# Retimed attention and retention tasks inside the mixer's cooperative schedule

A Trainium2 kernel in Tile, reviewed for correctness before it was run.

## The reference

~~~python
import math
import jax, jax.numpy as jnp
from jax import lax
import numpy as np
D_MODEL = 1024
BATCH = 1
SEQ = 512
DEPTH = 2
HEAD_DIM = 64
ATTN_Q_HEADS = D_MODEL // (2 * HEAD_DIM)
ATTN_KV_HEADS = max(1, ATTN_Q_HEADS // 4)
RET_HEADS = D_MODEL // (2 * HEAD_DIM)
ATTN_WIDTH = ATTN_Q_HEADS * HEAD_DIM
KV_WIDTH = ATTN_KV_HEADS * HEAD_DIM
RET_WIDTH = RET_HEADS * HEAD_DIM
MIX_WIDTH = ATTN_WIDTH + RET_WIDTH
IN_SPLITS = (ATTN_WIDTH,
             ATTN_WIDTH + KV_WIDTH,
             ATTN_WIDTH + 2 * KV_WIDTH,
             ATTN_WIDTH + 2 * KV_WIDTH + RET_WIDTH,
             ATTN_WIDTH + 2 * KV_WIDTH + 2 * RET_WIDTH,
             ATTN_WIDTH + 2 * KV_WIDTH + 3 * RET_WIDTH)
IN_WIDTH = ATTN_WIDTH + 2 * KV_WIDTH + 4 * RET_WIDTH
WINDOW = 128
ATTN_BLOCK = 128
RET_CHUNK = 128
ROPE_THETA = 10000.0
RET_THETA = 10000.0
D_FF = ((8 * D_MODEL // 3 + 127) // 128) * 128
LN_EPS = 1e-5
GN_EPS = 1e-6
DEEPNORM_ALPHA = (2 * DEPTH) ** 0.25
DEEPNORM_BETA = (8 * DEPTH) ** -0.25
kernel_name = "hybrid_swa_sink_retention_macaron_deepnorm"
def layer_norm(x, g, b):
    xf = x.astype(jnp.float32)
    mu = jnp.mean(xf, axis=-1, keepdims=True)
    var = jnp.mean(jnp.square(xf - mu), axis=-1, keepdims=True)
    return ((xf - mu) * lax.rsqrt(var + LN_EPS)).astype(x.dtype) * g + b
def swiglu_ffn(x, w_gu, w_down):
    a, u = jnp.split(x @ w_gu, 2, axis=-1)
    return (jax.nn.silu(a) * u) @ w_down
def rope_tables(seq):
    pos = jnp.arange(seq, dtype=jnp.float32)
    inv_freq = ROPE_THETA ** (-jnp.arange(0, HEAD_DIM, 2, dtype=jnp.float32) / HEAD_DIM)
    ang = pos[:, None] * inv_freq[None, :]
    return jnp.cos(ang), jnp.sin(ang)
def retention_rotation_tables(seq):
    pos = jnp.arange(seq, dtype=jnp.float32)
    ang_freq = 1.0 / (RET_THETA ** jnp.linspace(0.0, 1.0, HEAD_DIM // 2, dtype=jnp.float32))
    ang = pos[:, None] * ang_freq[None, :]
    return jnp.cos(ang), jnp.sin(ang)
def apply_rope(x, cos, sin):
    c = cos[:, None, :].astype(x.dtype)
    s = sin[:, None, :].astype(x.dtype)
    x1, x2 = jnp.split(x, 2, axis=-1)
    return jnp.concatenate([x1 * c - x2 * s, x2 * c + x1 * s], axis=-1)
def apply_pair_rotation(x, cos, sin):
    c = cos[:, None, :].astype(x.dtype)
    s = sin[:, None, :].astype(x.dtype)
    xe = x[..., 0::2]
    xo = x[..., 1::2]
    return jnp.stack([xe * c - xo * s, xo * c + xe * s], axis=-1).reshape(x.shape)
def sliding_window_sink_attention(q, k, v, sinks):
    B, S, Hq, D = q.shape
    Hkv = k.shape[2]
    G = Hq // Hkv
    C = ATTN_BLOCK
    N = S // C
    qb = (q * (HEAD_DIM ** -0.5)).reshape(B, N, C, Hkv, G, D)
    def with_prev_block(t):
        tb = t.reshape(B, N, C, Hkv, D)
        prev = jnp.pad(tb, ((0, 0), (1, 0), (0, 0), (0, 0), (0, 0)))[:, :-1]
        return jnp.concatenate([prev, tb], axis=2)
    kk = with_prev_block(k)
    vv = with_prev_block(v)
    s = jnp.einsum('bnqhgd,bnkhd->bnhgqk', qb, kk).astype(jnp.float32)
    q_idx = jnp.arange(C)[:, None]
    k_rel = jnp.arange(2 * C)[None, :] - C
    rel = q_idx - k_rel
    band = (rel >= 0) & (rel < WINDOW)
    valid = (jnp.arange(N)[:, None] * C + k_rel) >= 0
    mask = band[None, :, :] & valid[:, None, :]
    s = jnp.where(mask[None, :, None, None, :, :], s, -jnp.inf)
    sink = sinks.astype(jnp.float32).reshape(Hkv, G)[None, None, :, :, None, None]
    m = jnp.maximum(jnp.max(s, axis=-1, keepdims=True), sink)
    p = jnp.exp(s - m)
    denom = jnp.sum(p, axis=-1, keepdims=True) + jnp.exp(sink - m)
    o = jnp.einsum('bnhgqk,bnkhd->bnqhgd', (p / denom).astype(v.dtype), vv)
    return o.reshape(B, S, Hq * D)
def multiscale_retention(q, k, v, gate):
    B, S, H, D = q.shape
    C = RET_CHUNK
    N = S // C
    log_gamma = jnp.log1p(-jnp.exp2(-5.0 - jnp.arange(H, dtype=jnp.float32)))
    idx = jnp.arange(C, dtype=jnp.float32)
    diff = idx[:, None] - idx[None, :]
    decay = jnp.where(diff[None] >= 0,
                      jnp.exp(jnp.maximum(diff, 0.0)[None] * log_gamma[:, None, None]), 0.0)
    w_k = jnp.exp((C - 1.0 - idx)[None, :] * log_gamma[:, None])
    w_q = jnp.exp((idx + 1.0)[None, :] * log_gamma[:, None])
    g_chunk = jnp.exp(C * log_gamma)
    qc = q.reshape(B, N, C, H, D)
    kc = k.reshape(B, N, C, H, D)
    vc = v.reshape(B, N, C, H, D)
    scores = jnp.einsum('bnihd,bnjhd->bnhij', qc, kc) * decay
    intra = jnp.einsum('bnhij,bnjhe->bnihe', scores, vc)
    kv = jnp.einsum('bnjhd,hj,bnjhe->bnhde', kc, w_k, vc)
    def step(state, kv_n):
        return state * g_chunk[None, :, None, None] + kv_n, state
    init = jnp.zeros((B, H, D, D), dtype=kv.dtype)
    _, states = lax.scan(step, init, jnp.moveaxis(kv, 1, 0))
    states = jnp.moveaxis(states, 0, 1)
    cross = jnp.einsum('bnihd,hi,bnhde->bnihe', qc, w_q, states)
    o = (intra + cross).reshape(B, S, H, D).astype(jnp.float32)
    mu = jnp.mean(o, axis=-1, keepdims=True)
    var = jnp.mean(jnp.square(o - mu), axis=-1, keepdims=True)
    o = ((o - mu) * lax.rsqrt(var + GN_EPS)).reshape(B, S, H * D).astype(gate.dtype)
    return jax.nn.silu(gate) * o
def hybrid_mixer(x, w_in, w_out, sinks, rope_cos, rope_sin, ret_cos, ret_sin):
    B, S, _ = x.shape
    h = x @ w_in
    qa, ka, va, qr, kr, vr, gr = jnp.split(h, IN_SPLITS, axis=-1)
    qa = apply_rope(qa.reshape(B, S, ATTN_Q_HEADS, HEAD_DIM), rope_cos, rope_sin)
    ka = apply_rope(ka.reshape(B, S, ATTN_KV_HEADS, HEAD_DIM), rope_cos, rope_sin)
    va = va.reshape(B, S, ATTN_KV_HEADS, HEAD_DIM)
    y_attn = sliding_window_sink_attention(qa, ka, va, sinks)
    qr = apply_pair_rotation(qr.reshape(B, S, RET_HEADS, HEAD_DIM), ret_cos, ret_sin)
    kr = apply_pair_rotation(kr.reshape(B, S, RET_HEADS, HEAD_DIM), ret_cos, ret_sin) * (HEAD_DIM ** -0.5)
    y_ret = multiscale_retention(qr, kr, vr.reshape(B, S, RET_HEADS, HEAD_DIM), gr)
    return jnp.concatenate([y_attn, y_ret], axis=-1) @ w_out
def setup_inputs(seed: int = 0) -> dict:
    key = jax.random.key(seed)
    ks = jax.random.split(key, 16)
    f32 = jnp.float32
    x = jax.random.normal(ks[0], (BATCH, SEQ, D_MODEL), f32)
    col_scale = jnp.concatenate([
        jnp.ones((ATTN_WIDTH + KV_WIDTH,), f32),
        jnp.full((KV_WIDTH,), DEEPNORM_BETA, f32),
        jnp.ones((2 * RET_WIDTH,), f32),
        jnp.full((RET_WIDTH,), DEEPNORM_BETA, f32),
        jnp.ones((RET_WIDTH,), f32)])
    w_in = jax.random.normal(ks[1], (DEPTH, D_MODEL, IN_WIDTH), f32) * (D_MODEL ** -0.5) * col_scale
    w_out = jax.random.normal(ks[2], (DEPTH, MIX_WIDTH, D_MODEL), f32) * (MIX_WIDTH ** -0.5) * DEEPNORM_BETA
    attn_sinks = 0.5 * jax.random.normal(ks[3], (DEPTH, ATTN_Q_HEADS), f32)
    ffn1_w_gu = jax.random.normal(ks[4], (DEPTH, D_MODEL, 2 * D_FF), f32) * (D_MODEL ** -0.5) * DEEPNORM_BETA
    ffn1_w_down = jax.random.normal(ks[5], (DEPTH, D_FF, D_MODEL), f32) * (D_FF ** -0.5) * DEEPNORM_BETA
    ffn2_w_gu = jax.random.normal(ks[6], (DEPTH, D_MODEL, 2 * D_FF), f32) * (D_MODEL ** -0.5) * DEEPNORM_BETA
    ffn2_w_down = jax.random.normal(ks[7], (DEPTH, D_FF, D_MODEL), f32) * (D_FF ** -0.5) * DEEPNORM_BETA
    ln1_g = 1.0 + 0.02 * jax.random.normal(ks[8], (DEPTH, D_MODEL), f32)
    ln1_b = 0.02 * jax.random.normal(ks[9], (DEPTH, D_MODEL), f32)
    ln2_g = 1.0 + 0.02 * jax.random.normal(ks[10], (DEPTH, D_MODEL), f32)
    ln2_b = 0.02 * jax.random.normal(ks[11], (DEPTH, D_MODEL), f32)
    ln3_g = 1.0 + 0.02 * jax.random.normal(ks[12], (DEPTH, D_MODEL), f32)
    ln3_b = 0.02 * jax.random.normal(ks[13], (DEPTH, D_MODEL), f32)
    return {"x": x, "w_in": w_in, "w_out": w_out, "attn_sinks": attn_sinks,
            "ffn1_w_gu": ffn1_w_gu, "ffn1_w_down": ffn1_w_down,
            "ffn2_w_gu": ffn2_w_gu, "ffn2_w_down": ffn2_w_down,
            "ln1_g": ln1_g, "ln1_b": ln1_b, "ln2_g": ln2_g, "ln2_b": ln2_b,
            "ln3_g": ln3_g, "ln3_b": ln3_b}
def reference(x, w_in, w_out, attn_sinks, ffn1_w_gu, ffn1_w_down, ffn2_w_gu, ffn2_w_down,
              ln1_g, ln1_b, ln2_g, ln2_b, ln3_g, ln3_b):
    S = x.shape[1]
    rope_cos, rope_sin = rope_tables(S)
    ret_cos, ret_sin = retention_rotation_tables(S)
    for l in range(DEPTH):
        x = layer_norm(DEEPNORM_ALPHA * x + 0.5 * swiglu_ffn(x, ffn1_w_gu[l], ffn1_w_down[l]),
                       ln1_g[l], ln1_b[l])
        x = layer_norm(DEEPNORM_ALPHA * x + hybrid_mixer(x, w_in[l], w_out[l], attn_sinks[l],
                                                         rope_cos, rope_sin, ret_cos, ret_sin),
                       ln2_g[l], ln2_b[l])
        x = layer_norm(DEEPNORM_ALPHA * x + 0.5 * swiglu_ffn(x, ffn2_w_gu[l], ffn2_w_down[l]),
                       ln3_g[l], ln3_b[l])
    return x
_drawn_inputs = setup_inputs
def setup_inputs(seed=0):
    import zlib
    import numpy as np
    out = dict(_drawn_inputs(seed))
    spreads = {}
    factors = {}
    for name, (base, spread) in spreads.items():
        noise = np.random.default_rng([zlib.crc32(name.encode()), seed]).standard_normal(out[name].shape)
        drawn = base * np.exp(spread * noise) if base else spread * noise
        out[name] = __import__('jax').numpy.asarray(drawn.astype(out[name].dtype))
    for name, factor in factors.items():
        out[name] = (out[name] * factor).astype(out[name].dtype)
    return out
~~~

## The kernel before

This version passed the check below.

Parts that the change does not touch are left out, as marked.

~~~python
import math
from contextlib import ExitStack
import concourse.bass as bass
from concourse import mybir
from concourse.masks import make_identity
F32 = mybir.dt.float32
F32R = mybir.dt.float32r
AF = mybir.ActivationFunctionType
ALU = mybir.AluOpType
AX = mybir.AxisListType
PSUM = bass.MemoryType.PSUM
DEPTH = 2
SEQ = 512
D = 1024
DFF = 2816
P = 128
KC = D // P
NFP = DFF // 256
NF = DFF // P
NT = SEQ // P
HD = 64
ALPHA = (2 * DEPTH) ** 0.25
LN_EPS = 1e-5
GN_EPS = 1e-6
SCALE = HD ** -0.5
TAIL = 2
FIRSTKEY = (0, 0)
GROUPS = 5
HALF = 2 * GROUPS
FIRST = 2 * HALF
PAIRS = [(m, min(4, HALF - m)) for m in range(0, HALF, 4)]
UBUFS = 6
AHEAD = 8
LOOK = 6
DELAY = (5, 5, 9, 9)
STEPS = ((4, 2, 2), (3, 2, 3), (3, 3, 2), (3, 2, 2))
QA, KA, VA, QR, KR, VR, GR = 0, 512, 640, 768, 1280, 1792, 2304
SYNC = mybir.DependencyInfo(mybir.DependencyClass.Sync, mybir.DependencyReason.DATA)
NOSYNC = mybir.DependencyInfo(mybir.DependencyClass.NoSync, mybir.DependencyReason.DATA)
class Weights:
    def __init__(self, T, items):
        self.T, self.items = T, items
        self.emitted = self.taken = self.out = 0
        self.ready = []
        self.raws = {}
        self.last = {raw: i for i, (raw, _, _, _) in enumerate(items)}
    def pump(self, most=None):
        while self.emitted < len(self.items) and self.emitted < self.taken + LOOK:
            if most is not None and self.emitted >= most:
                return
            raw, load, pool, cut = self.items[self.emitted]
            if pool is None and self.out >= UBUFS:
                return
            if raw is not None:
                self.load(raw, load)
            if pool is None:
                self.out += 1
                hi, lo = self.T.units()
            else:
                hi, lo = pool()
            self.ready.append(cut(self.raws.get(raw), hi, lo))
            self.emitted += 1
            held = sum(self.last[r] >= self.emitted for r in self.raws)
            for r2, l2, _, _ in self.items[self.emitted : self.emitted + AHEAD]:
                if held == 2:
                    break
                if r2 is not None and r2 not in self.raws:
                    self.load(r2, l2)
                    held += 1
    def load(self, raw, fn):
        if raw not in self.raws:
            self.raws[raw] = fn()
    def take(self):
        self.out += 1
        return self.T.units()
    def get(self):
        self.pump()
        self.taken += 1
        return self.ready.pop(0)
    def done(self, n=1):
        self.out -= n
        self.pump()
class Trunk:
    def __init__(self, tc, ctx):
        self.tc, self.nc = tc, tc.nc
        self.n = 0
        self.now = 0
        self.pin = True
        self.tasks = []
        self.later = []
        self.pace = None
        self.full = None
        self.powers = {}
        self.halves = 2
        nc = self.nc
        self.base = ctx.enter_context(tc.tile_pool(name="base", bufs=1))
        self.rawp = ctx.enter_context(tc.tile_pool(name="rawp", bufs=2))
        self.near = ctx.enter_context(tc.tile_pool(name="near", bufs=1))
        nc.gpsimd.memset(self.near.tile([P, 16], F32, name="apart"), 0.0)
        self.unit = ctx.enter_context(tc.tile_pool(name="unit", bufs=UBUFS))
        self.small = ctx.enter_context(tc.tile_pool(name="small", bufs=3))
        self.psum = ctx.enter_context(tc.tile_pool(name="psum", bufs=8, space=PSUM))
        nc.gpsimd.memset(self.small.tile([P, 8], F32, tag="behind", name="behind", bufs=1), 0.0)
        self.ident = self.base.tile([P, P], F32, name="ident")
        make_identity(nc, self.ident)
        self.mhalf = self.base.tile([P, 8], F32, name="mhalf")
        nc.vector.memset(self.mhalf, -0.5)
        self.stats = [self.base.tile([P, 2, 8], F32, name=f"st{i}") for i in range(3)]
        self.norms = 0
        self.xh = self.base.tile([P, KC, SEQ], F32R, name="xh")
        self.xl = self.base.tile([P, KC, SEQ], F32R, name="xl")
        self.Y = self.base.tile([P, NT, D], F32, name="Y")
    def spawn(self, gen, delay=0):
        task = [self.now + delay, gen]
        self.tasks.append(task)
        return task
    def run(self, task):
        w = next(task[1], None)
        if w is None:
            self.tasks.remove(task)
            return False
        task[0] = self.now + w
        return True
    def step(self):
        self.now += 1
        for task in list(self.tasks):
            while task in self.tasks and task[0] <= self.now:
                self.run(task)
    def finish(self, tasks):
        for task in tasks:
            while task in self.tasks:
                self.run(task)
    def nm(self, s):
        self.n += 1
        return f"{s}_{self.n}"
    def ps(self):
        return self.psum.tile([P, 512], F32, tag="ps", name=self.nm("ps"))
    def raw(self):
        return self.rawp.tile([P, 2048], F32, tag="raw", name=self.nm("raw"))
    def units(self, pool=None, tag="u", bufs=None):
        pool = pool or self.unit
        kw = {} if bufs is None else {"bufs": bufs}
        hi = pool.tile([P, 1024], F32R, tag=tag + "h", name=self.nm("uh"), **kw)
        lo = pool.tile([P, 1024], F32R, tag=tag + "l", name=self.nm("ul"), **kw)
        return hi, lo
# ... lines 146 to 151 left out
    def fetch(self, dst, src):
        ins = self.nc.sync.dma_start(dst, src)
        if self.pace is not None:
            self.tc.add_manual_dep(ins.ins, self.pace.ins.name, SYNC, reason="the queues are for the sums first")
# ... lines 156 to 161 left out
    def chain(self, ins, prev):
        if prev is not None:
            self.tc.add_manual_dep(ins.ins, prev.ins.name, NOSYNC, reason="bank order")
        return ins
    def cols_item(self, w, c0, key):
        def load():
            v = self.raw().rearrange("p (k c) -> p k c", k=KC)
            src = w[:, c0 : c0 + 256].rearrange("(k p) c -> p k c", p=P)
            if self.later is not None:
                self.later.append(lambda: self.nc.sync.dma_start(v[:, :, P:], src[:, :, P:]))
                for k0 in range(0, KC, KC // (1 if self.later[1:] else 2)):
                    k1 = k0 + KC // (1 if self.later[1:] else 2)
# ... lines 174 to 204 left out
    def heads_item(self, w, cp, key):
        def load():
            v = self.raw().rearrange("p (k v e) -> p k v e", k=KC, v=2)
            for kv in range(2):
                c0 = QA + kv * 256 + cp * P
                self.nc.sync.dma_start(v[:, :, kv, :], w[:, c0 : c0 + P].rearrange("(k p) c -> p k c", p=P))
            return v
        def cut(c):
# ... lines 213 to 230 left out
    def rows_item(self, w, r0, key, pools, heads=False):
        def load():
            v = self.raw().rearrange("p (c n) -> p c n", c=2)
            if heads:
                for kv in range(2):
                    q0 = kv * 256 + r0 // 2
                    self.nc.sync.dma_start(v[kv * HD : (kv + 1) * HD],
                                           w[q0 : q0 + P, :].rearrange("(c p) n -> p c n", p=HD))
            else:
# ... lines 240 to 247 left out
    def seven_items(self, a, u):
# ... lines 249 to 258 left out
        def s12(q):
            def go(v, hi, lo):
                s = sums[q] = self.spool.tile([P, 4, KC // 2, P], F32, tag="S", name=self.nm("S"), bufs=2)
# ... lines 262 to 298 left out
    def down_items(self, w, key, tail):
        R = {}
# ... lines 301 to 304 left out
        def begin(i, m, place, go):
            def f(*args):
# ... lines 307 to 309 left out
                R[i, m] = pool.tile([P, n, 512], F32, tag=tag, name=self.nm("R"), bufs=2)
# ... lines 311 to 352 left out
    def mix_items(self, w_in, w_out, key):
        items = self.cols_item(w_in, KA, (key, "kv"))
        for cp in range(2):
            items += self.heads_item(w_in, cp, (key, "q", cp))
# ... lines 357 to 367 left out
    def proj(self, out, u, t0, t1):
        hv, lv = u
        for k in range(KC):
            self.mm3(out, (hv[:, k, :], lv[:, k, :]),
                     (self.xh[:, k, t0:t1], self.xl[:, k, t0:t1]), k == 0, k == KC - 1)
            if k == KC - 1 or (k == KC // 2 - 1 and t1 - t0 == SEQ):
                yield
    def lead(self, out, u):
        for _ in range(8):
# ... lines 377 to 411 left out
    def y_to_xT(self, t):
        self.to_xT(self.Y[:, t, :512], t, 0)
        self.to_xT(self.Y[:, t, 512:], t, 4)
        yield 0
    def load_ln(self, pool, g, b, tag="ln", bufs=None):
        kw = {} if bufs is None else {"bufs": bufs}
        gb = pool.tile([P, 2, D], F32, tag=tag, name=self.nm("ln"), **kw)
# ... lines 419 to 421 left out
    def norm(self, t, halves, gb, out=None, delay=4, scale=(ALPHA, ALPHA)):
# ... lines 423 to 432 left out
        mv = self.small.tile([P, 3], F32, tag="mv", name=self.nm("mv"))
# ... lines 434 to 436 left out
        rs = self.small.tile([P, 1], F32, tag="rs", name=self.nm("rs"))
# ... lines 438 to 445 left out
        if out is None:
            self.pend.append(self.spawn(self.y_to_xT(t), delay))
    def tail_units(self):
        return self.units(self.fpool, "tl", TAIL)
    def ffn(self, g_, b, out=None):
        nc, tc, W = self.nc, self.tc, self.W
        with ExitStack() as ctx:
            hpool = ctx.enter_context(tc.tile_pool(name=self.nm("ffnh"), bufs=1))
            self.spool = ctx.enter_context(tc.tile_pool(name=self.nm("ffns"), bufs=1))
            gctx = ExitStack()
            gp = self.gpool = gctx.enter_context(tc.tile_pool(name=self.nm("ffng"), bufs=1))
            hT = hpool.tile([P, NF, SEQ], F32, name=self.nm("hT"))
            H = KC // 2
            Th = gp.tile([P, 4, H, 256], F32R, name=self.nm("Th"))
            Tl = gp.tile([P, 4, H, 256], F32R, name=self.nm("Tl"))
            x = hT[:, NF - KC :, :]
            B = [[x[:, i * H : (i + 1) * H, j * 256 : (j + 1) * 256] for j in range(2)] for i in range(2)]
            spare = hT[:, NF - KC - H : NF - KC, :256]
            def whole(i):
# ... lines 465 to 467 left out
                tc.add_manual_dep(ins.ins, self.powers[2 + i].ins.name, NOSYNC, reason="the norm first")
# ... lines 469 to 471 left out
            def sums_of_x():
                if not self.powers:
                    for i, j in ((0, 0), (1, 0), (0, 1), (1, 1)):
                        add(i, j)
                        yield 1
                nc.vector.tensor_sub(B[0][0], B[0][1], B[0][0])
                self.split(Th[:, 0], Tl[:, 0], B[0][0])
                nc.vector.tensor_sub(spare, B[1][1], B[0][0])
                self.split(Th[:, 2], Tl[:, 2], spare)
                yield 1
                nc.vector.tensor_sub(B[0][1], B[1][1], B[0][1])
                self.split(Th[:, 1], Tl[:, 1], B[0][1])
                yield 2
                nc.vector.tensor_sub(B[1][0], B[1][0], spare)
                self.split(Th[:, 3], Tl[:, 3], B[1][0])
                yield 1
            def product(out, u, ui, b, new=True):
                for k in range(H):
# ... lines 490 to 496 left out
            def glu7(fp):
                A, B, C, Q = [], [], [], []
                for m in range(2):
                    A.append(self.ps())
                    B.append(self.ps())
                    Q.append(gp.tile([P, 3, 256], F32, tag="Q", name=self.nm("Q"), bufs=4))
                    u = W.get()
# ... lines 504 to 510 left out
                    nc.vector.tensor_add(Q[m][:, 0], Q[m][:, 0], B[m][:, :256])
                    yield
                us = W.get()
                u22 = W.get()
                for m in range(2):
                    C.append(self.ps())
                    u = W.get() if m else us
                    product(C[m], u, 0, T1)
# ... lines 519 to 533 left out
                s21 = gp.tile([P, 256], F32, tag="s21", name=self.nm("s21"), bufs=2)
# ... lines 535 to 543 left out
            def gate(f, a, u, t0, t1):
                sa = gp.tile([P, 768], F32, tag="Q", name=self.nm("Q"), bufs=4)
# ... lines 546 to 553 left out
            def entry():
# ... lines 555 to 567 left out
                self.full = None
                xs = self.spawn(sums_of_x(), 0)
                self.run(xs)
                for c in range(2):
# ... lines 572 to 576 left out
            def first_entry():
# ... lines 578 to 582 left out
                for t0 in (0, 256):
# ... lines 584 to 587 left out
                    if not t0:
                        self.finish(self.pend[2:])
                        xs = self.spawn(sums_of_x(), 1)
                    more.append(self.ps())
                    self.projs(more[-1][:, :256], us[4], t0, t0 + 256)
                W.done()
# ... lines 594 to 614 left out
            pool = self.fpool = ctx.enter_context(tc.tile_pool(name=self.nm("ffnd"), bufs=1))
# ... lines 616 to 628 left out
            s1 = pool.tile([P, 4, 256], F32, tag="tlh", name=self.nm("s1"), bufs=TAIL)
            def after(ins, *ij):
                tc.add_manual_dep(ins.ins, self.lows[0, (ij,)].ins.name, NOSYNC, reason="splits first")
# ... lines 632 to 642 left out
            def operands():
                ms = range(len(PAIRS))
                for m in ms[1:]:
                    yield from operand(part(m, 0, 1))
                for m in ms:
                    yield from operand(part(m, 0, 0))
                for m in ms:
                    yield from fifth(m)
                for m in ms:
                    yield from operand(part(m, 0, 0))
                for m in ms:
                    yield from third(m)
                for m in ms:
                    yield from operand(part(m, 1, 0))
                room = pool.tile([P, 2, TAIL, 512], F32R, tag="hr", name=self.nm("hr"), bufs=2)
                self.split(room[:, 0], room[:, 1], hT[:, FIRST:, :])
                for q in range(TAIL):
                    yield room[:, 0, q : q + 1], room[:, 1, q : q + 1]
                for m in ms:
                    yield from operand(part(m, 1, 1))
            def seventh(banks, u, h, new, groups=(0, 1)):
                for i in groups:
# ... lines 665 to 676 left out
            def take():
                u, h = W.get(), ahead.pop(0)
                ahead.append(next(split, None))
                return u, h
            low, high = [acc[t][0] for t in (2, 3)], [acc[t][1] for t in (2, 3)]
            left, right = [acc[t][0] for t in (0, 1)], [acc[t][1] for t in (0, 1)]
            def into(banks, t0, q, scale, sign=ALU.add):
                for i, b_ in enumerate(banks):
                    y = self.Y[:, t0 + i, q * 512 : (q + 1) * 512]
                    nc.vector.scalar_tensor_tensor(out=y, in0=y, scalar=scale, in1=b_, op0=ALU.mult, op1=sign)
            def tail(t):
                for q in range(2):
                    for i, (u, h) in enumerate(last):
                        down(FIRST + i, u, h, t, q)
                    self.step()
                self.norm(t, acc[t], gb, out, DELAY[t], (1.0 if t < 2 else ALPHA, 1.0))
            for n, (banks, new, more) in enumerate((
                    (left, True, None), (low, True, (0, 0, ALPHA)), (high, True, (0, 1, ALPHA)),
                    (low, False, (0, 1, 1.0, ALU.subtract)), (right, True, None),
                    (low, False, (2, 1, ALPHA, ALU.subtract)), (low, False, None))):
                if n == 6:
                    last = [take() for _ in range(TAIL)]
                    self.pend = []
                    for t in range(2):
                        tail(t)
                    if out is not None:
                        continue
                if n == 4:
                    gb = self.load_ln(pool, g_, b)
                for g in range(GROUPS):
                    u, h = take()
                    seventh(banks, u, h, new and g == 0)
                    if more and g == GROUPS - 1:
                        into(banks, *more)
                    W.done(2 if n == 0 and g == 1 else 1)
            us = [take() for _ in range(GROUPS)] if out is not None else []
            for t in range(2, NT):
                for u, h in us:
                    seventh(low, u, h, False, (t - 2,))
                tail(t)
            W.done(len(us))
    def big(self, shape, dt=F32):
        return self.mpool.tile(shape, dt, tag="t4k", name=self.nm("b"), bufs=8)
    def out_units(self):
        return self.big([P, 1024], F32R), self.big([P, 1024], F32R)
    def tmp(self, tag, bufs, dt=F32):
        return self.cpool.tile([P, 512], dt, tag=tag, name=self.nm(tag), bufs=bufs)
    def mixer(self, sinks, cst, g, b):
        nc, tc, W = self.nc, self.tc, self.W
        with ExitStack() as ctx:
            cp = self.cpool = ctx.enter_context(tc.tile_pool(name=self.nm("mixc"), bufs=1))
            pool = self.mpool = ctx.enter_context(tc.tile_pool(name=self.nm("mix"), bufs=1))
            self.c = {}
            c = self.c
            def const(name, tag=None):
                ap = cst[name]
                c[name] = cp.tile(list(ap.shape), F32, tag=tag or name, name=self.nm(name))
                nc.sync.dma_start(c[name], ap)
            const("ropeC", "cos")
            const("ropeS", "sin")
            for name in ("band", "causal", "diag", "rsc"):
                const(name)
            sk = c["sk"] = cp.tile([P, 8], F32, name=self.nm("sk"))
            nc.sync.dma_start(sk, sinks.partition_broadcast(P))
            c["nsk"] = cp.tile([P, 8], F32, name=self.nm("nsk"))
            nc.vector.tensor_scalar_mul(c["nsk"], sk, -1.0)
            self.kT = [self.tmp("qk", 6, F32R) for _ in range(2)]
            vaT = self.tmp("rr", 10)
            va = self.va = cp.tile([P, NT, P], F32, name=self.nm("va"))
            self.qT = [[self.big([P, 2, SEQ], F32R) for _ in range(2)] for _ in range(2)]
            self.O = pool.tile([P, NT, 512], F32, name=self.nm("O"))
            yah = pool.tile([P, 4, SEQ], F32R, name=self.nm("yah"))
            yal = pool.tile([P, 4, SEQ], F32R, name=self.nm("yal"))
            self.ya = (yah, yal)
            vr = self.vr = pool.tile([P, NT, 512], F32, tag="vr", name=self.nm("vr"))
            def emit_T(kind, u, t0, t1):
                n = t1 - t0
                b_ = self.ps()
                self.projs(b_[:, :n], u, t0, t1)
                C, S = c["ropeC"][:, t0:t1], c["ropeS"][:, t0:t1]
                if kind == "v":
                    nc.scalar.copy(vaT[:, t0:t1], b_[:, :n])
                    return
                r_ = self.tmp("rr", 10)
                self.rotate(r_[:, :n], b_, C, S, n)
                if kind == "k":
                    hi, lo = (x[:, t0:t1] for x in self.kT)
                else:
                    hi, lo = (x[:, kind % 2, t0:t1] for x in self.qT[kind // 2])
                self.split(hi, lo, r_[:, :n])
            first = [(kind, W.get()) for kind in ("k", "v", 0, 1, 2)]
            self.finish(self.pend[:2])
            for kind, u in first:
                if kind in (1, 2):
                    self.finish([self.pend[1 + kind]])
                emit_T(kind, u, 0, 256)
            self.pend = []
            for kind, u in first:
                emit_T(kind, u, 256, SEQ)
                W.done()
            emit_T(3, W.get(), 0, SEQ)
            W.done()
            const("retC", "cos")
            const("retS", "sin")
            b_ = self.ps()
            for n in range(NT):
                nc.tensor.transpose(b_[:, n * P : (n + 1) * P], vaT[:, n * P : (n + 1) * P], self.ident)
            nc.scalar.copy(va, b_.rearrange("p (n c) -> p n c", n=NT))
            att, ret = [], []
            us = [W.get() for _ in range(4)]
            for t in range(NT):
                acc = self.ps()
                self.proj_tok(acc, us, t)
                if t == 0:
                    for n in range(NT):
                        att.append(self.spawn(self.attention(n), 5 * n))
                nc.scalar.copy(vr[:, t, :], acc)
            W.done(4)
            for pp in range(2):
                kq = [[None, None], [None, None]]
                for i in range(2):
                    for cc in range(2):
                        b_ = self.ps()
                        self.projs(b_, W.get(), 0, SEQ)
                        W.done()
                        dst = self.tmp("qk", 6)
                        self.rotate(dst, b_, c["retC"], c["retS"], SEQ)
                        kq[cc][i] = dst
                        if i:
                            p = pp * 2 + cc
                            ret.append(self.spawn(self.retention(p, kq[cc][1], kq[cc][0]), STEPS[p][0]))
            us = [W.get() for _ in range(4)]
            gates = []
            for t in range(NT):
                acc = self.ps()
                self.proj_tok(acc, us, t)
                sg = self.tmp("rr", 10)
                nc.scalar.activation(sg, acc, AF.Silu)
                gates.append(sg)
                if t == 2:
                    self.finish(att)
            W.done(4)
            def gated(t):
                nc.vector.tensor_mul(gates[t], gates[t], self.O[:, t, :])
                yield 1
                self.to_xT(gates[t], t, 0)
            wo = [W.get() for _ in range(8)]
            self.pend = []
            accs = {}
            def half(t, part):
                ts = slice(t * P, (t + 1) * P)
                if part == 0:
                    accs[t] = [self.ps() for _ in range(2)]
                yh, yl = (self.xh, self.xl) if part else self.ya
                for cc in range(4):
                    j = part * 4 + cc
                    for h in range(2):
                        hs = slice(h * 512, (h + 1) * 512)
                        self.mm3(accs[t][h], (yh[:, cc, ts], yl[:, cc, ts]), (wo[j][0][:, hs], wo[j][1][:, hs]),
                                 j == 0, j == 7)
                    if cc % 2:
                        self.step()
                if part:
                    self.norm(t, accs[t], gb)
            half(0, 0)
            self.finish(ret)
            gb = self.load_ln(pool, g, b, "vr")
            gd = [self.spawn(gated(t), 2 * t) for t in range(NT)]
            half(1, 0)
            for t in range(NT):
                self.finish([gd[t]])
                half(t, 1)
                if t + 2 < NT:
                    half(t + 2, 0)
            W.done(4)
    def rotate(self, dst, src, C, S, n):
        nc = self.nc
        sw = self.tmp("sw", 2)
        for q in range(4):
            o = q ^ 1
            nc.scalar.copy(sw[q * 32 : q * 32 + 32, :n], src[o * 32 : o * 32 + 32, :n])
        nc.vector.tensor_mul(dst, src[:, :n], C)
        nc.gpsimd.tensor_mul(sw[:, :n], sw[:, :n], S)
        nc.vector.tensor_add(dst, dst, sw[:, :n])
    def attention(self, n):
        nc = self.nc
        c = self.c
        k0 = max(n - 1, 0) * P
        nk = (n + 1) * P - k0
        nb = nk // P
        ns = slice(n * P, (n + 1) * P)
        mm = nc.tensor.matmul
        s = [self.big([P, 4, 2 * P]) for _ in range(2)]
        for c2 in range(2):
            sb = [self.ps().rearrange("p (c k) -> p c k", c=2) for _ in range(2)]
            q, k = self.qT[c2], self.kT
            for cc in range(2):
                for i, (qi, ki) in enumerate(((0, 0), (0, 1), (1, 0))):
                    for kv in range(2):
                        pr = slice(kv * HD, (kv + 1) * HD)
                        mm(sb[kv][:, cc, :nk], q[qi][pr, cc, ns], k[ki][pr, k0 : k0 + nk], start=i == 0, stop=i == 2)
            for kv in range(2):
                nc.vector.tensor_tensor(out=s[kv][:, c2 * 2 : c2 * 2 + 2, :nk], in0=sb[kv][:, :, :nk],
                                        in1=c["band"][:, None, 2 * P - nk :].to_broadcast([P, 2, nk]), op=ALU.min)
        for kv in range(2):
            hs = slice(kv * 4, kv * 4 + 4)
            den = self.small.tile([P, 4], F32, tag="den", name=self.nm("den"))
            m = self.small.tile([P, 4], F32, tag="m", name=self.nm("m"))
            nc.vector.tensor_reduce(out=m, in_=s[kv][:, :, :nk], op=ALU.max, axis=AX.X)
            nc.vector.scalar_tensor_tensor(out=m, in0=m, scalar=-SCALE, in1=c["nsk"][:, hs], op0=ALU.mult, op1=ALU.min)
            es = self.small.tile([P, 4], F32, tag="es", name=self.nm("es"))
            nc.vector.tensor_add(es, m, c["sk"][:, hs])
            for cc in range(4):
                nc.scalar.activation(s[kv][:, cc, :nk], s[kv][:, cc, :nk], AF.Exp, bias=m[:, cc : cc + 1], scale=SCALE,
                                     accum_out=den[:, cc : cc + 1])
            nc.scalar.activation(es, es, AF.Exp)
            nc.vector.tensor_add(den, den, es)
            nc.vector.reciprocal(den, den)
            for cc in range(4):
                nc.scalar.activation(s[kv][:, cc, :nk], s[kv][:, cc, :nk], AF.Copy, scale=den[:, cc : cc + 1])
            yield 3
        pT = []
        for kv in range(2):
            pT.append(self.big([P, 2, 512]))
            for kb in range(nb):
                tb = self.ps()
                for cc in range(4):
                    nc.tensor.transpose(tb[:, cc * P : (cc + 1) * P], s[kv][:, cc, kb * P : (kb + 1) * P], self.ident)
                nc.scalar.copy(pT[kv][:, kb, :], tb)
            yield 1 + kv
        yb = self.ps()
        for kb in range(nb):
            blk = n - nb + 1 + kb
            for kv in range(2):
                cs = slice(kv * HD, (kv + 1) * HD)
                mm(yb[cs, :], self.va[:, blk, cs], pT[kv][:, kb, :], start=kb == 0, stop=kb == nb - 1)
        self.split(self.ya[0][:, :, ns], self.ya[1][:, :, ns], yb.rearrange("p (c q) -> p c q", c=4))
    def retention(self, p, qT, kT):
        nc = self.nc
        c, vr, O = self.c, self.vr, self.O
        cj, wk, wq, g128 = (c["rsc"][:, i, :] for i in range(4))
        hp = slice(2 * p, 2 * p + 2)
        ST = []
        banks = [self.ps() for _ in range(2)]
        for n in range(NT):
            ns = slice(n * P, (n + 1) * P)
            for h, sb in enumerate(banks):
                pr = slice(h * HD, (h + 1) * HD)
                nc.tensor.matmul(sb[:, ns], kT[pr, ns], qT[pr, ns], start=True, stop=True)
        for h, sb in enumerate(banks):
            st = self.tmp("rr", 10).rearrange("p (n i) -> p n i", n=NT)
            nc.vector.scalar_tensor_tensor(out=st, in0=sb.rearrange("p (n i) -> p n i", n=NT),
                                           scalar=cj[:, 2 * p + h : 2 * p + h + 1],
                                           in1=c["causal"][:, None, :].to_broadcast([P, NT, P]),
                                           op0=ALU.mult, op1=ALU.mult)
            ST.append(st)
        kb = self.ps()
        for n in range(NT - 1):
            ns = slice(n * P, (n + 1) * P)
            nc.tensor.transpose(kb[:, ns], kT[:, ns], self.ident)
        N3 = (NT - 1) * P
        kw = self.tmp("rr", 10)[:, :N3]
        nc.vector.tensor_tensor(out=kw.rearrange("p (n h e) -> p n h e", n=NT - 1, h=2),
                                in0=kb[:, :N3].rearrange("p (n h e) -> p n h e", n=NT - 1, h=2),
                                in1=wk[:, None, hp, None].to_broadcast([P, NT - 1, 2, HD]), op=ALU.mult)
        yield STEPS[p][1]
        kvb = self.ps()
        for n in range(NT - 1):
            ns = slice(n * P, (n + 1) * P)
            nc.tensor.matmul(kvb[:, ns], kw[:, ns], vr[:, n, p * P : (p + 1) * P], start=True, stop=True)
        st = self.tmp("rr", 10)[:, :N3].rearrange("p (n e) -> p n e", n=NT - 1)
        nc.vector.tensor_tensor(out=st, in0=kvb[:, :N3].rearrange("p (n e) -> p n e", n=NT - 1),
                                in1=c["diag"][:, None, :].to_broadcast([P, NT - 1, P]), op=ALU.mult)
        for n in range(1, NT - 1):
            nc.vector.scalar_tensor_tensor(out=st[:, n, :], in0=st[:, n - 1, :], scalar=g128[:, p : p + 1],
                                           in1=st[:, n, :], op0=ALU.mult, op1=ALU.add)
        yield STEPS[p][2]
        ob = self.ps()
        prev = None
        for n in range(NT):
            ns = slice(n * P, (n + 1) * P)
            if n:
                ins = nc.tensor.matmul(ob[:, ns], qT[:, ns], st[:, n - 1, :], start=True, stop=False)
                prev = self.chain(ins, prev)
            for h in range(2):
                o0 = n * P + h * HD
                ins = nc.tensor.matmul(ob[:, o0 : o0 + HD], ST[h][:, n, :],
                                       vr[:, n, p * P + h * HD : p * P + (h + 1) * HD],
                                       start=n == 0, stop=n == 0 or h == 1)
                prev = self.chain(ins, prev)
        G = 2 * NT
        oc = self.tmp("rr", 10).rearrange("p (n h e) -> p n h e", n=NT, h=2)
        nc.vector.tensor_tensor(out=oc, in0=ob.rearrange("p (n h e) -> p n h e", n=NT, h=2),
                                in1=wq[:, None, hp, None].to_broadcast([P, NT, 2, HD]), op=ALU.mult)
        ocg = oc.rearrange("p n h e -> p (n h) e")
        mu = self.small.tile([P, G], F32, tag="gmu", name=self.nm("gmu"))
        nc.vector.tensor_reduce(out=mu, in_=ocg, op=ALU.add, axis=AX.X)
        nc.vector.tensor_scalar_mul(mu, mu, 1.0 / HD)
        nc.vector.tensor_tensor(out=ocg, in0=ocg, in1=mu[:, :, None].to_broadcast([P, G, HD]), op=ALU.subtract)
        sq = self.tmp("rr", 10).rearrange("p (g e) -> p g e", g=G)
        nc.scalar.activation(sq, ocg, AF.Square)
        yield 2
        var = self.small.tile([P, G], F32, tag="gvar", name=self.nm("gvar"))
        nc.vector.tensor_reduce(out=var, in_=sq, op=ALU.add, axis=AX.X)
        nc.vector.tensor_scalar(out=var, in0=var, scalar1=1.0 / HD, scalar2=GN_EPS, op0=ALU.mult, op1=ALU.add)
        nc.gpsimd.tensor_tensor(out=var, in0=var, in1=self.mhalf[:, :G], op=ALU.pow)
        nc.vector.tensor_tensor(out=O[:, :, p * P : (p + 1) * P].rearrange("p n (h e) -> p n h e", h=2), in0=oc,
                                in1=var.rearrange("p (n h) -> p n h", n=NT)[:, :, :, None].to_broadcast([P, NT, 2, HD]),
                                op=ALU.mult)
def build(tc, x, w_in, w_out, sinks, f1gu, f1d, f2gu, f2d, l1g, l1b, l2g, l2b, l3g, l3b, cst, out):
    with ExitStack() as ctx:
        T = Trunk(tc, ctx)
        nc = tc.nc
        def load_x(t):
            nc.sync.dma_start(T.Y[:, t, :], x[0, t * P : (t + 1) * P, :])
        load_x(0)
        load_x(1)
        T.warm(7)
        items = []
        for l in range(DEPTH):
            items += T.ffn_items(f1gu[l], f1d[l], (l, 0))
            items += T.mix_items(w_in[l], w_out[l], (l, 1))
            items += T.ffn_items(f2gu[l], f2d[l], (l, 2))
        T.W = Weights(T, items)
        for i in (0, 1):
            T.W.load(items[i][0], items[i][1])
        for fn in T.later:
            fn()
        load_x(2)
        load_x(3)
        for t in range(2):
            T.to_xT(T.Y[:, t, :512], t, 0)
        T.warm(2)
        T.W.pump(1)
        T.later = None
        for t in range(2):
            T.to_xT(T.Y[:, t, 512:], t, 4)
        T.rest()
        T.pend = [T.spawn(iter(()), 0) for t in range(2)]
        T.pend += [T.spawn(T.y_to_xT(t), DELAY[3]) for t in range(2, NT)]
        for l in range(DEPTH):
            T.ffn(l1g[l], l1b[l])
# ... lines 1019 to 1048 left out
_INS = ['x', 'w_in', 'w_out', 'attn_sinks', 'ffn1_w_gu', 'ffn1_w_down', 'ffn2_w_gu', 'ffn2_w_down',
        'ln1_g', 'ln1_b', 'ln2_g', 'ln2_b', 'ln3_g', 'ln3_b']
_OUTS = [((1, SEQ, D), 'float32')]
def kernel(**inputs):
# ... lines 1053 to 1059 left out
    for name in _INS:
        a = _np.ascontiguousarray(inputs[name])
        arrays[f"in_{name}_dram"] = a
        args.append(nc.dram_tensor(f"in_{name}_dram", a.shape, _mybir.dt.from_np(a.dtype), kind="ExternalInput").ap())
    for name, a in tables().items():
        arrays[f"c_{name}_dram"] = a
        cst[name] = nc.dram_tensor(f"c_{name}_dram", a.shape, _mybir.dt.from_np(a.dtype), kind="ExternalInput").ap()
    out = nc.dram_tensor("out_0_dram", _OUTS[0][0], F32, kind="ExternalOutput").ap()
# ... lines 1068 to 1072 left out
~~~

## The change

The mixer interleaves attention and retention generators with projection matmuls by counting steps, and this version retimes them. Both key-value halves of an attention block now transpose their probabilities in one stage, after a longer wait behind the second softmax. The fourth attention block starts one step earlier, when the second block has given back its buffers, and the last retention pair also starts one step earlier. The aim is a denser tensor engine and a shorter tail before the output projection, with the arithmetic unchanged.

~~~diff
--- before.py
+++ after.py
@@ -32,9 +32,9 @@
 UBUFS = 6
 AHEAD = 8
 LOOK = 6
 DELAY = (5, 5, 9, 9)
-STEPS = ((4, 2, 2), (3, 2, 3), (3, 3, 2), (3, 2, 2))
+STEPS = ((4, 2, 2), (3, 2, 3), (3, 3, 2), (2, 2, 2))
 QA, KA, VA, QR, KR, VR, GR = 0, 512, 640, 768, 1280, 1792, 2304
 SYNC = mybir.DependencyInfo(mybir.DependencyClass.Sync, mybir.DependencyReason.DATA)
 NOSYNC = mybir.DependencyInfo(mybir.DependencyClass.NoSync, mybir.DependencyReason.DATA)
 class Weights:
@@ -788,9 +788,9 @@
                 acc = self.ps()
                 self.proj_tok(acc, us, t)
                 if t == 0:
                     for n in range(NT):
-                        att.append(self.spawn(self.attention(n), 5 * n))
+                        att.append(self.spawn(self.attention(n), (0, 5, 10, 14)[n]))
                 nc.scalar.copy(vr[:, t, :], acc)
             W.done(4)
             for pp in range(2):
                 kq = [[None, None], [None, None]]
@@ -893,18 +893,18 @@
             nc.vector.tensor_add(den, den, es)
             nc.vector.reciprocal(den, den)
             for cc in range(4):
                 nc.scalar.activation(s[kv][:, cc, :nk], s[kv][:, cc, :nk], AF.Copy, scale=den[:, cc : cc + 1])
-            yield 3
+            yield 3 + kv
         pT = []
         for kv in range(2):
             pT.append(self.big([P, 2, 512]))
             for kb in range(nb):
                 tb = self.ps()
                 for cc in range(4):
                     nc.tensor.transpose(tb[:, cc * P : (cc + 1) * P], s[kv][:, cc, kb * P : (kb + 1) * P], self.ident)
                 nc.scalar.copy(pT[kv][:, kb, :], tb)
-            yield 1 + kv
+        yield 2
         yb = self.ps()
         for kb in range(nb):
             blk = n - nb + 1 + kb
             for kv in range(2):
~~~

## The check

The check is the build for the chip, then a run in the instruction-level simulator with its race detector on. The run must end, and the outputs must be finite and agree with the reference within bounds. The ways it can end:

A. it passes
B. a data race: two accesses to the same memory (SBUF, PSUM or DRAM) that nothing orders, a PSUM bank conflict among them
C. a semaphore race: a wait that different increments can meet, or an increment or clear that is not ordered with a wait and can change what the wait sees
D. deadlock or hang: instructions wait on each other for ever, whether the build finds the cycle, the simulator stops, or the run times out
E. NaN or inf turns up in an output or on the way
F. wrong values: finite, but they differ from the reference by more than the check allows
G. a read of memory that was never written or still holds another tile's data, or an access out of bounds
H. the build refuses the kernel: no space, an operand or instruction that the hardware rules do not allow, or a check of the builder such as low-precision accumulation
I. the chip stops the program with an error

## The review, before the run

The edit changes trace order only. No shape, operand, dtype or address expression differs, so the real risk is slot order in the shared tags. Steps below are counted from the spawn of the attention tasks. `proj` yields twice for a 512-wide output. `proj_tok` is not shown; its work equals two such steps, so two is assumed.

**`t4k`, 8 slots (`big`).** `qT` holds four until block 3's scores. Each block adds two `s` tiles and two `pT` tiles.
- Block 0 runs at 1, 4, 8, 10, because a delay of 0 first runs on the next step.
- Block 1 runs at 5, 8, 12, 14; block 2 at 10, 13, 17, 19; block 3 at 14, 17, 21, 23.
- Step 8: 4 + `s0` 2 + `s1` 2 = 8. Block 0 has `nb` = 1, so each half's transposes finish with an `s0` tile before the matching `pT` is written.
- Step 10: block 0 comes first in `self.tasks`, so its `yb` matmuls release `pT0` before `s2` is written. That gives 4 + 2 + 2 = 8.
- Step 12: 4 + `s1` 2 + `s2` 2 = 8, and `pT1[0]` would be a ninth tile. With `nb` = 2 its first copy is traced before the transposes that last read `s1[0]`. Those transposes need only a second `ps` bank, so they can run ahead of the blocked copy and free the slot. `pT1[1]` follows the same way from `s1[1]`. The old code had the same dependence.
- Step 14 is the tight new one. Block 1 ends at 5+3+4+2 = 14 and block 3 starts at 14. `for task in list(self.tasks)` visits block 1 first, so `pT1` is released ahead of `s3`: 4 + `s2` 2 + `s3` 2 = 8.
- From there `qT` is free, so `pT2` at 17 and `pT3` at 21 have room.

**`out_units` in the same tag.** These tiles stay live to the end of the mixer, so `pT3` must not be traced behind all of them. `LOOK` lets the first output weight be emitted after the seventh retention projection, at about step 20. `pT3[0]` stays at 21 and `pT3[1]` moves from 22 to 21, so neither falls further behind. `pT2[0]` moves from 16 to 17, where slots are spare. The pool choice per item is not shown, but the old order was no kinder.

**PSUM, 8 banks.** A merged transpose stage takes four `tb` banks in a row beside one live projection bank, so five are enough. Each `tb` is read by one `nc.scalar.copy`. `yb` still follows both halves. Its two `kv` groups lie in different partition halves, and the Trainium skill's PSUM page treats groups in different quadrants of a bank as independent.

**`qk`, 6 slots.** `kT` holds two and the first retention pass four. The fifth destination is written near step 16; block 3's scores, the last readers of `kT`, are now at 14 instead of 15. This is safer than before.

**`rr`, 10 slots.** Retention 2 runs at 23, 26, 28, 30. Retention 3 moves from 25, 27, 29, 31 to 24, 26, 28, 30. With `sg` tiles at 24, 26, 28 and 30, live counts are 7 after step 24, 8 after 26, 7 after 28 and 4 after 30. With one step per `proj_tok` the peak is exactly 10.

**Ordering and ends.** Tile tracks the readers and writers of every tile touched. The `chain` edges on `ob`, whose `start=True` matmuls clear bank bits, are unchanged. `self.finish(att)` and `self.finish(ret)` still precede the readers of `ya` and `O` that need them. `vr` is reloaded as `gb` only after `finish(ret)`.

**Small tiles and reads.** `den`, `m`, `es`, `gmu` and `gvar` have three buffers each, and the moves keep each tile's life within one stage. Block 0 leaves `pT[kv][:, 1, :]` unwritten, but `yb` loops over `range(nb)` and never reads it. Both `yield` edits leave valid generator control flow, and `(0, 5, 10, 14)[n]` covers `NT` = 4.

**Numerics.** The same operations run on the same values.

Least trust: the `t4k` handover at steps 12 to 14, where all eight slots are in use.

A 93%, B 1%, C 0.5%, D 3.5%, E 0.3%, F 0.7%, G 0.5%, H 0.4%, I 0.1%
Forecast: A

## The result

The version passed the check. It also gave the right result on a Trainium2 chip.

## An earlier try

An earlier version of this change deadlocked:

~~~text
DeadlockException: Deadlock detected!
Tile ln_714_5313 (needed by I-5314, InstDMACopy from kernel.py::156) is waiting for a slot of tag 'vr' of pool 'mix_429' (bufs=1); all of that tag's slots are held by vr_449_3640.
Tile uh_701_5259 (needed by I-5261, InstTensorCopy from kernel.py::150) is waiting for a slot of tag 'uh' of pool 'unit' (bufs=6); all of that tag's slots are held by uh_564_4529, uh_576_4602, uh_600_4727, uh_617_4813, uh_652_4987, uh_698_5253.
Tile b_655_5016 (needed by I-5022, InstTensorCopy from kernel.py::910) is waiting for a slot of tag 't4k' of pool 'mix_429' (bufs=8); all of that tag's slots are held by b_635_4912, b_636_4913, b_642_4962, b_643_4963, b_647_4977, b_648_4978, b_649_4981, b_650_4982.
Tile raw_705_5267 (needed by I-5268, InstDMACopy from kernel.py::156) is waiting for a slot of tag 'raw' of pool 'rawp' (bufs=2); all of that tag's slots are held by raw_651_4985, raw_700_5257.
If the tiles on a line above must be live at the same time, raise bufs= for their tag or give some of them another tag.
  line 1073, in kernel: with _tile.TileContext(nc) as tc:
~~~

From that version to this one:

~~~diff
--- before.py
+++ after.py
@@ -27,19 +27,19 @@
 FIRSTKEY = (0, 0)
 GROUPS = 5
 HALF = 2 * GROUPS
 FIRST = 2 * HALF
 PAIRS = [(m, min(4, HALF - m)) for m in range(0, HALF, 4)]
 UBUFS = 6
 AHEAD = 8
 LOOK = 6
 DELAY = (5, 5, 9, 9)
-STEPS = ((4, 2, 2), (3, 2, 3), (3, 3, 2), (3, 2, 2))
+STEPS = ((4, 2, 2), (3, 2, 3), (3, 3, 2), (2, 2, 2))
 QA, KA, VA, QR, KR, VR, GR = 0, 512, 640, 768, 1280, 1792, 2304
 SYNC = mybir.DependencyInfo(mybir.DependencyClass.Sync, mybir.DependencyReason.DATA)
 NOSYNC = mybir.DependencyInfo(mybir.DependencyClass.NoSync, mybir.DependencyReason.DATA)
 class Weights:
     def __init__(self, T, items):
         self.T, self.items = T, items
         self.emitted = self.taken = self.out = 0
         self.ready = []
         self.raws = {}
@@ -80,19 +80,18 @@
     def done(self, n=1):
         self.out -= n
         self.pump()
 class Trunk:
     def __init__(self, tc, ctx):
         self.tc, self.nc = tc, tc.nc
         self.n = 0
         self.now = 0
         self.pin = True
-        self.beat = 1
         self.tasks = []
         self.later = []
         self.pace = None
         self.full = None
         self.powers = {}
         self.halves = 2
         nc = self.nc
         self.base = ctx.enter_context(tc.tile_pool(name="base", bufs=1))
         self.rawp = ctx.enter_context(tc.tile_pool(name="rawp", bufs=2))
@@ -118,20 +117,18 @@
     def run(self, task):
         w = next(task[1], None)
         if w is None:
             self.tasks.remove(task)
             return False
         task[0] = self.now + w
         return True
     def step(self):
         self.now += 1
-        if self.now % self.beat:
-            return
         for task in list(self.tasks):
             while task in self.tasks and task[0] <= self.now:
                 self.run(task)
     def finish(self, tasks):
         for task in tasks:
             while task in self.tasks:
                 self.run(task)
     def nm(self, s):
         self.n += 1
@@ -779,27 +776,26 @@
                 W.done()
             emit_T(3, W.get(), 0, SEQ)
             W.done()
             const("retC", "cos")
             const("retS", "sin")
             b_ = self.ps()
             for n in range(NT):
                 nc.tensor.transpose(b_[:, n * P : (n + 1) * P], vaT[:, n * P : (n + 1) * P], self.ident)
             nc.scalar.copy(va, b_.rearrange("p (n c) -> p n c", n=NT))
-            self.beat = 2
             att, ret = [], []
             us = [W.get() for _ in range(4)]
             for t in range(NT):
                 acc = self.ps()
                 self.proj_tok(acc, us, t)
                 if t == 0:
                     for n in range(NT):
-                        att.append(self.spawn(self.attention(n), 5 * n))
+                        att.append(self.spawn(self.attention(n), (0, 5, 10, 14)[n]))
                 nc.scalar.copy(vr[:, t, :], acc)
             W.done(4)
             for pp in range(2):
                 kq = [[None, None], [None, None]]
                 for i in range(2):
                     for cc in range(2):
                         b_ = self.ps()
                         self.projs(b_, W.get(), 0, SEQ)
                         W.done()
@@ -838,19 +834,18 @@
                         hs = slice(h * 512, (h + 1) * 512)
                         self.mm3(accs[t][h], (yh[:, cc, ts], yl[:, cc, ts]), (wo[j][0][:, hs], wo[j][1][:, hs]),
                                  j == 0, j == 7)
                     if cc % 2:
                         self.step()
                 if part:
                     self.norm(t, accs[t], gb)
             half(0, 0)
             self.finish(ret)
-            self.beat = 1
             gb = self.load_ln(pool, g, b, "vr")
             gd = [self.spawn(gated(t), 2 * t) for t in range(NT)]
             half(1, 0)
             for t in range(NT):
                 self.finish([gd[t]])
                 half(t, 1)
                 if t + 2 < NT:
                     half(t + 2, 0)
             W.done(4)
@@ -893,28 +888,28 @@
             nc.vector.tensor_add(es, m, c["sk"][:, hs])
             for cc in range(4):
                 nc.scalar.activation(s[kv][:, cc, :nk], s[kv][:, cc, :nk], AF.Exp, bias=m[:, cc : cc + 1], scale=SCALE,
                                      accum_out=den[:, cc : cc + 1])
             nc.scalar.activation(es, es, AF.Exp)
             nc.vector.tensor_add(den, den, es)
             nc.vector.reciprocal(den, den)
             for cc in range(4):
                 nc.scalar.activation(s[kv][:, cc, :nk], s[kv][:, cc, :nk], AF.Copy, scale=den[:, cc : cc + 1])
-            yield 3
+            yield 3 + kv
         pT = []
         for kv in range(2):
             pT.append(self.big([P, 2, 512]))
             for kb in range(nb):
                 tb = self.ps()
                 for cc in range(4):
                     nc.tensor.transpose(tb[:, cc * P : (cc + 1) * P], s[kv][:, cc, kb * P : (kb + 1) * P], self.ident)
                 nc.scalar.copy(pT[kv][:, kb, :], tb)
-            yield 1 + kv
+        yield 2
         yb = self.ps()
         for kb in range(nb):
             blk = n - nb + 1 + kb
             for kv in range(2):
                 cs = slice(kv * HD, (kv + 1) * HD)
                 mm(yb[cs, :], self.va[:, blk, cs], pT[kv][:, kb, :], start=kb == 0, stop=kb == nb - 1)
         self.split(self.ya[0][:, :, ns], self.ya[1][:, :, ns], yb.rearrange("p (c q) -> p c q", c=4))
     def retention(self, p, qT, kT):
         nc = self.nc
~~~

## Which parts matter

Each of these was run through the same check:

- the change without its part at lines 36 to 36 (from `STEPS = ((4, 2, 2), (3, 2, 3), (3, 3, 2), (3, 2, 2))`) of the kernel before: passed the check
- the change without its part at lines 792 to 792 (from `att.append(self.spawn(self.attention(n), 5 * n))`) of the kernel before: passed the check
- the change without its part at lines 897 to 897 (from `yield 3`) of the kernel before: passed the check

## Why

The values could not move, because the edit alters only when generator stages are traced. What it could break is the order of first writes in the shared tags, and `t4k` with `bufs=8` is the critical one.

**The boundary, counted from the printed code.** The steps assume that each `proj_tok` and each full-width projection takes two, and that the first four output-weight items use `out_units`. The lines for both are left out above.
- `LOOK = 6` and `while ... self.emitted < self.taken + LOOK` put the first output pair after the seventh retention projection, at step 20. The second follows at step 22.
- The third and fourth come in the four `W.get()` calls for the gates, still at step 22.
- Four pairs are eight tiles, the whole tag. They live until `half` has read them, and `half` also reads `ya`, which block 3 must write.
- So block 3's `pT` tiles must be traced by step 22. Here block 3 runs at 14, 17, 21 and 23, so both are traced at 21. Before the change they came at 21 and 22.

**The earlier try fell over this edge.**
- `self.beat = 2` let `step` run tasks only on even counts. With `5 * n` and the old yields, block 3's first `pT` moved to 23 or 24, depending on parity.
- The names fit. All eight `t4k` holders are adjacent pairs numbered 635 to 650. An `s` pair would be followed by seven other names (four `ps`, then `den`, `m` and `es`) before any other `big` tile, a `pT` tile is separated from the next by a `ps` name, and `qT` was named before `vr_449`. That leaves `out_units` among the printed callers of `big`.
- After `uh_652` come its low half, 653, and the first gate `acc`, 654. `b_655` is then the first tile named by a task in the gate loop. Block 2's `pT` tiles fall before step 22 for either parity, so it is block 3's.
- In code order the holders come first, then `b_655`, then the `half` matmuls. `b_655` waits for the output weights to be released. They wait for `half`, which waits for `ya`, which needs `b_655`.

The waits on `uh_701`, `raw_705` and `ln_714` come later in the code. The message does not show each link from them back to `b_655`.

**The parts.** Each of the three listed parts could be left out and the check still passed.
- Without the start list, block 3 runs at 15, 18 and 22: the last step before the boundary.
- Without `yield 3 + kv`, its `pT` tiles come at 20.
- Without the `STEPS` edit, nothing in `t4k` moves.

Leaving out only the merge of the two transpose yields was not run.

**A small slip.** A delay of 16 for block 3 would put its `pT` tiles at 23, past the boundary on which the earlier try deadlocked; not run.

**Other places.** At step 14, block 1's `yb` is traced before `s3`, because `for task in list(self.tasks)` runs in spawn order. There is also more room: block 3's first-pass (`c2` = 0) score matmuls are the last readers of `qT[0]`, and they precede the first write of `s3`. In `rr`, bringing the last retention pair forward still fitted ten slots, since the check passed both with and without it. `finish(att)` and `finish(ret)` stay before the reads they protect.

**Not settled.** The exact step numbers rest on left-out lines, and no run measured the margin.

## On a chip

This version also gave the right result on a Trainium2 chip, so its correctness does not rest on the simulator alone. The check's race detector looks for PSUM bank conflicts; on the chip, the Trainium skill's PSUM page says, such a conflict is reported as `PSUM_COLLISION` without stalling. Whether the retiming is faster is not shown by anything above.

## The review in hindsight

The forecast was right. The step that decided it was the count of block 3 against the output weights: "`pT3[0]` stays at 21 and `pT3[1]` moves from 22 to 21, so neither falls further behind". That is the boundary on which the earlier try deadlocked.

The flaw is in the ranking. The review stopped at "the first output weight" near step 20 and argued by comparison with the old order. It did not count when the fourth pair fills the tag. Continuing with `LOOK` through the four gate `W.get()` calls gives step 22, so the margin was one step.

It put the least trust in "the `t4k` handover at steps 12 to 14" instead. At step 14 it counted all of `qT` as still held when `s3` needs slots. The loop over `c2` shows that block 3's `c2 = 0` scores finish with `qT[0]` before the first write into `s`, so two more slots can be free there.

## What to carry to other kernels

When a change retimes cooperative tasks that share a slot tag with prefetched tiles, count the step at which the prefetch fills the whole tag. Check that every tile needed to release those long-lived tiles is traced before that step. Delaying whole tasks, as the step divider did here, can push one stage past the boundary though no buffer size changes. In a deadlock report, the order of tile names can show which allocation overtook which.
